# Re-interleaving of value projections with operand preparation in the layer-1 front phase (PLAN, its step loop and the values generator)

A Trainium2 kernel in Tile, reviewed for correctness before it was run.

## The reference

~~~python
import math
import jax, jax.numpy as jnp
from jax import lax
import numpy as np
D_MODEL = 1024
BATCH = 1
SEQ = 1024
DEPTH = 2
GRID_W = 64
HEAD_DIM = 64
BLOCK = 128
A_HEADS = 8
A_KV = 2
B_HEADS = 8
B_KV = 2
WINDOW = 128
C_HEADS = 16
NA_ROWS = 8
NA_COLS = 16
MEM_LEN = 256
M_HEADS = 4
M_HEAD_DIM = 128
MEM_W = M_HEADS * M_HEAD_DIM
REL_BUCKETS = 32
REL_MAX_DIST = 128
ROPE_THETA = 10000.0
EPS = 1e-6
MIX_EVEN = A_HEADS * HEAD_DIM + B_HEADS * HEAD_DIM + MEM_W
MIX_ODD = C_HEADS * HEAD_DIM + MEM_W
SPLIT_EVEN = [A_HEADS * HEAD_DIM, A_KV * HEAD_DIM, A_KV * HEAD_DIM,
              B_HEADS * HEAD_DIM, B_KV * HEAD_DIM, B_KV * HEAD_DIM,
              MEM_W, MIX_EVEN]
SPLIT_ODD = [C_HEADS * HEAD_DIM, C_HEADS * HEAD_DIM, C_HEADS * HEAD_DIM,
             MEM_W, MIX_ODD]
IN_EVEN = sum(SPLIT_EVEN)
IN_ODD = sum(SPLIT_ODD)
N_EVEN = (DEPTH + 1) // 2
N_ODD = DEPTH // 2
kernel_name = "hybrid_grid_encoder_block"
def rmsnorm(x, g):
    xf = x.astype(jnp.float32)
    y = xf * lax.rsqrt(jnp.mean(xf * xf, axis=-1, keepdims=True) + EPS)
    return (y * g.astype(jnp.float32)).astype(x.dtype)
def split_cols(z, sizes):
    offs = [int(v) for v in np.cumsum(sizes)[:-1]]
    return jnp.split(z, offs, axis=-1)
def _rotate_axis(xa, ang):
    x1, x2 = jnp.split(xa, 2, axis=-1)
    c = jnp.cos(ang)[None, :, None, :]
    s = jnp.sin(ang)[None, :, None, :]
    return jnp.concatenate([x1 * c - x2 * s, x1 * s + x2 * c], axis=-1)
def rope_2d(x, row, col):
    half = x.shape[-1] // 2
    nf = half // 2
    freqs = jnp.power(ROPE_THETA, -jnp.arange(nf, dtype=jnp.float32) / nf)
    xf = x.astype(jnp.float32)
    ang_r = row.astype(jnp.float32)[:, None] * freqs
    ang_c = col.astype(jnp.float32)[:, None] * freqs
    out = jnp.concatenate([_rotate_axis(xf[..., :half], ang_r),
                           _rotate_axis(xf[..., half:], ang_c)], axis=-1)
    return out.astype(x.dtype)
def t5_bucket(rel):
    nb = REL_BUCKETS // 2
    max_exact = nb // 2
    ret = jnp.where(rel > 0, nb, 0)
    n = jnp.abs(rel)
    nf = jnp.maximum(n, 1).astype(jnp.float32)
    large = max_exact + (jnp.log(nf / max_exact) / math.log(REL_MAX_DIST / max_exact)
                         * (nb - max_exact)).astype(jnp.int32)
    large = jnp.minimum(large, nb - 1)
    return ret + jnp.where(n < max_exact, n, large)
def global_gqa(q, k, v):
    B, S, Hq, dh = q.shape
    Hkv = k.shape[2]
    G = Hq // Hkv
    nb = S // BLOCK
    scale = dh ** -0.5
    qb = q.reshape(B, nb, BLOCK, Hkv, G, dh).transpose(1, 0, 2, 3, 4, 5)
    def one(qblk):
        s = jnp.einsum('bqkgd,bskd->bkgqs', qblk, k).astype(jnp.float32) * scale
        p = jax.nn.softmax(s, axis=-1).astype(v.dtype)
        return jnp.einsum('bkgqs,bskd->bqkgd', p, v)
    o = lax.map(one, qb)
    return o.transpose(1, 0, 2, 3, 4, 5).reshape(B, S, Hq * dh)
def window_gqa(q, k, v, sink, rel_bias):
    B, S, Hq, dh = q.shape
    Hkv = k.shape[2]
    G = Hq // Hkv
    nb = S // BLOCK
    span = BLOCK + 2 * WINDOW
    scale = dh ** -0.5
    kp = jnp.pad(k, ((0, 0), (WINDOW, WINDOW), (0, 0), (0, 0)))
    vp = jnp.pad(v, ((0, 0), (WINDOW, WINDOW), (0, 0), (0, 0)))
    qpos = jnp.arange(BLOCK)
    kpos = jnp.arange(span) - WINDOW
    rel = kpos[None, :] - qpos[:, None]
    band = jnp.abs(rel) <= WINDOW
    bias = rel_bias.astype(jnp.float32)[t5_bucket(rel)]
    bias = bias.transpose(2, 0, 1).reshape(Hkv, G, BLOCK, span)
    sk = sink.astype(jnp.float32).reshape(Hkv, G)[None, :, :, None, None]
    qb = q.reshape(B, nb, BLOCK, Hkv, G, dh).transpose(1, 0, 2, 3, 4, 5)
    def one(args):
        i, qblk = args
        start = i * BLOCK
        kb = lax.dynamic_slice_in_dim(kp, start, span, axis=1)
        vb = lax.dynamic_slice_in_dim(vp, start, span, axis=1)
        apos = start + kpos
        valid = band & (apos >= 0)[None, :] & (apos < S)[None, :]
        s = jnp.einsum('bqkgd,bskd->bkgqs', qblk, kb).astype(jnp.float32) * scale + bias
        s = jnp.where(valid, s, -jnp.inf)
        m = jnp.maximum(jnp.max(s, axis=-1, keepdims=True), sk)
        p = jnp.exp(s - m)
        denom = jnp.sum(p, axis=-1, keepdims=True) + jnp.exp(sk - m)
        return jnp.einsum('bkgqs,bskd->bqkgd', (p / denom).astype(v.dtype), vb)
    o = lax.map(one, (jnp.arange(nb), qb))
    return o.transpose(1, 0, 2, 3, 4, 5).reshape(B, S, Hq * dh)
def neighborhood_attn(q, k, v, rpb):
    B, S, H, dh = q.shape
    rows = S // GRID_W
    kr = min(NA_ROWS, rows)
    scale = dh ** -0.5
    qg = q.reshape(B, rows, GRID_W, H, dh)
    kg = k.reshape(B, rows, GRID_W, H, dh)
    vg = v.reshape(B, rows, GRID_W, H, dh)
    col = jnp.arange(GRID_W)
    cs = jnp.clip(col - NA_COLS // 2, 0, GRID_W - NA_COLS)
    colmask = (col[None, :] >= cs[:, None]) & (col[None, :] < cs[:, None] + NA_COLS)
    dc = jnp.clip(col[None, :] - col[:, None] + NA_COLS - 1, 0, 2 * NA_COLS - 2)
    rpb_cols = rpb.astype(jnp.float32)[:, :, dc]
    def one(r):
        rs = jnp.clip(r - kr // 2, 0, rows - kr)
        kblk = lax.dynamic_slice_in_dim(kg, rs, kr, axis=1)
        vblk = lax.dynamic_slice_in_dim(vg, rs, kr, axis=1)
        qblk = lax.dynamic_index_in_dim(qg, r, axis=1, keepdims=False)
        dr = rs + jnp.arange(kr) - r + NA_ROWS - 1
        bias = jnp.take(rpb_cols, dr, axis=1).transpose(0, 2, 1, 3)
        s = jnp.einsum('bqhd,bikhd->bhqik', qblk, kblk).astype(jnp.float32) * scale + bias
        s = jnp.where(colmask[:, None, :], s, -jnp.inf)
        p = jax.nn.softmax(s.reshape(B, H, GRID_W, kr * GRID_W), axis=-1)
        p = p.reshape(B, H, GRID_W, kr, GRID_W).astype(v.dtype)
        return jnp.einsum('bhqik,bikhd->bqhd', p, vblk)
    o = lax.map(one, jnp.arange(rows))
    return o.transpose(1, 0, 2, 3, 4).reshape(B, S, H * dh)
def memory_attn(q, mk, mv):
    B, S, Hm, dm = q.shape
    s = jnp.einsum('bshd,bmhd->bhsm', q, mk).astype(jnp.float32) * (dm ** -0.5)
    p = jax.nn.softmax(s, axis=-1).astype(mv.dtype)
    return jnp.einsum('bhsm,bmhd->bshd', p, mv).reshape(B, S, Hm * dm)
def setup_inputs(seed: int = 0) -> dict:
    key = jax.random.key(seed)
    ks = jax.random.split(key, 16)
    f32 = jnp.float32
    nrm = lambda k, shp: jax.random.normal(k, shp, dtype=f32)
    return {
        "x": nrm(ks[0], (BATCH, SEQ, D_MODEL)),
        "mem": nrm(ks[1], (BATCH, MEM_LEN, D_MODEL)),
        "norm_gain": 1.0 + 0.05 * nrm(ks[2], (DEPTH, D_MODEL)),
        "mem_norm_gain": 1.0 + 0.05 * nrm(ks[3], (D_MODEL,)),
        "w_in_even": nrm(ks[4], (N_EVEN, D_MODEL, IN_EVEN)) * D_MODEL ** -0.5,
        "w_out_even": nrm(ks[5], (N_EVEN, MIX_EVEN, D_MODEL)) * MIX_EVEN ** -0.5,
        "q_norm_a": 1.0 + 0.05 * nrm(ks[6], (N_EVEN, HEAD_DIM)),
        "k_norm_a": 1.0 + 0.05 * nrm(ks[7], (N_EVEN, HEAD_DIM)),
        "sink_b": 0.5 * nrm(ks[8], (N_EVEN, B_HEADS)),
        "rel_bias": 0.5 * nrm(ks[9], (REL_BUCKETS, B_HEADS)),
        "w_in_odd": nrm(ks[10], (N_ODD, D_MODEL, IN_ODD)) * D_MODEL ** -0.5,
        "w_out_odd": nrm(ks[11], (N_ODD, MIX_ODD, D_MODEL)) * MIX_ODD ** -0.5,
        "rpb_c": 0.5 * nrm(ks[12], (N_ODD, C_HEADS, 2 * NA_ROWS - 1, 2 * NA_COLS - 1)),
        "w_mem_kv": nrm(ks[13], (DEPTH, D_MODEL, 2 * MEM_W)) * D_MODEL ** -0.5,
        "final_norm_gain": 1.0 + 0.05 * nrm(ks[14], (D_MODEL,)),
    }
def reference(x, mem, norm_gain, mem_norm_gain, w_in_even, w_out_even, q_norm_a, k_norm_a,
              sink_b, rel_bias, w_in_odd, w_out_odd, rpb_c, w_mem_kv, final_norm_gain):
    B, S, _ = x.shape
    t = jnp.arange(S)
    grid_row = t // GRID_W
    grid_col = t % GRID_W
    memn = rmsnorm(mem, mem_norm_gain)
    Mlen = mem.shape[1]
    for l in range(DEPTH):
        h = rmsnorm(x, norm_gain[l])
        mk, mv = jnp.split(memn @ w_mem_kv[l], 2, axis=-1)
        mk = mk.reshape(B, Mlen, M_HEADS, M_HEAD_DIM)
        mv = mv.reshape(B, Mlen, M_HEADS, M_HEAD_DIM)
        if l % 2 == 0:
            e = l // 2
            qa, ka, va, qb, kb, vb, qm, gate = split_cols(h @ w_in_even[e], SPLIT_EVEN)
            qa = rope_2d(rmsnorm(qa.reshape(B, S, A_HEADS, HEAD_DIM), q_norm_a[e]), grid_row, grid_col)
            ka = rope_2d(rmsnorm(ka.reshape(B, S, A_KV, HEAD_DIM), k_norm_a[e]), grid_row, grid_col)
            ya = global_gqa(qa, ka, va.reshape(B, S, A_KV, HEAD_DIM))
            yb = window_gqa(qb.reshape(B, S, B_HEADS, HEAD_DIM),
                            kb.reshape(B, S, B_KV, HEAD_DIM),
                            vb.reshape(B, S, B_KV, HEAD_DIM), sink_b[e], rel_bias)
            ym = memory_attn(qm.reshape(B, S, M_HEADS, M_HEAD_DIM), mk, mv)
            y = jnp.concatenate([ya, yb, ym], axis=-1) * jax.nn.silu(gate)
            x = x + y @ w_out_even[e]
        else:
            o = l // 2
            qc, kc, vc, qm, gate = split_cols(h @ w_in_odd[o], SPLIT_ODD)
            yc = neighborhood_attn(qc.reshape(B, S, C_HEADS, HEAD_DIM),
                                   kc.reshape(B, S, C_HEADS, HEAD_DIM),
                                   vc.reshape(B, S, C_HEADS, HEAD_DIM), rpb_c[o])
            ym = memory_attn(qm.reshape(B, S, M_HEADS, M_HEAD_DIM), mk, mv)
            y = jnp.concatenate([yc, ym], axis=-1) * jax.nn.silu(gate)
            x = x + y @ w_out_odd[o]
    return rmsnorm(x, final_norm_gain)
_drawn_inputs = setup_inputs
def setup_inputs(seed=0):
    import zlib
    import numpy as np
    out = dict(_drawn_inputs(seed))
    spreads = {}
    factors = {'norm_gain': 5.645,
     'mem_norm_gain': 8.0,
     'q_norm_a': 8.0,
     'k_norm_a': 8.0,
     'sink_b': 8.0,
     'rel_bias': 3.356}
    for name, (base, spread) in spreads.items():
        noise = np.random.default_rng([zlib.crc32(name.encode()), seed]).standard_normal(out[name].shape)
        drawn = base * np.exp(spread * noise) if base else spread * noise
        out[name] = __import__('jax').numpy.asarray(drawn.astype(out[name].dtype))
    for name, factor in factors.items():
        out[name] = (out[name] * factor).astype(out[name].dtype)
    return out
~~~

## The kernel before

This version passed the check below.

Parts that the change does not touch are left out, as marked.

~~~python
from collections import deque
from contextlib import ExitStack, contextmanager, nullcontext
from itertools import chain
import concourse.bass as bass
import concourse.tile as tile
import numpy as np
from concourse import mybir
F32 = mybir.dt.float32
F32R = mybir.dt.float32r
I32 = mybir.dt.int32
AF = mybir.ActivationFunctionType
OP = mybir.AluOpType
AX = mybir.AxisListType
PSUM = bass.MemoryType.PSUM
DRAM = bass.MemoryType.DRAM
T = 1024
D = 1024
KT = 8
MEM = 256
EPS = 1e-6
NEG = -1e30
UNIT = 4
PLAN = "x.x.V2V2V2V1V2V2V2V1x2z2V1V1V1V1V1V1V1V1VVVVVVVVVVVVVVVVx2z2z2z2"
SLOT = 4150
STEP = 1930
E_QA, E_KA, E_VA, E_QB, E_KB, E_VB, E_QM, E_G = 0, 4, 5, 6, 10, 11, 12, 16
O_Q, O_K, O_V, O_QM, O_G = 0, 8, 16, 24, 28
AHEAD = {
    "prep": dict(w=40),
    "l0": dict(sink=300, score=20, exp=60, part=150, close=120),
    "out0": dict(w=300),
    "front": dict(w=100, norm=300, sink=20, evict=500),
    "l1": dict(first=300, sink=300, evict=300, exp=200, flip=-20, part=200, pv=-60, close=60),
    "out1": dict(sink=150),
}
ROWS = (8, 9, 10, 11, 0, 1, 2, 3, 4, 5, 6, 7)
OUT = (dict(y=(("q", "q", "k", "k", "va"), ("q", "q", "k", "k", "v"), ("H",) * 6, ("H",) * 6, ("q", "q", "k", "k", "va"),
               ("q", "q", "k", "k", "v"), ("q", "q", "k", "k", "va")),
            c=(("P", "P"), ("P", "P"), ("P", "P"), ("yb", "yb"))),
       dict(y=(("P", "P", "q", "q", "v"), ("k", "k", "k", "k", "q", "q"), ("H",) * 6, ("H",) * 6, ("P", "P", "q", "q", "v"),
               ("k", "k", "k", "k", "q", "q"), ("H",) * 6),
            c=(("H", "H"), ("H", "H"), ("mk", "sg"), ("yb", "yb"))))
TC = dict(schedule_with_timeline_sim=True)
class Pinned:
    def __init__(self, tc, engine):
        self.tc, self.engine = tc, engine
    def __getattr__(self, name):
        return lambda *a, **k: self.tc.keep_in_program_order(getattr(self.engine, name)(*a, **k))
class Trunk:
    def __init__(self, tc, io):
        self.tc = tc
        self.nc = tc.nc
        self.io = io
        self.n = 0
        self.bufs = {}
        self.pools = {}
        self.alias = {}
        self.raw = False
        self.later, self.waiting, self.copies = None, deque(), deque([], 8)
        self.pe, self.ready, self.due = self.nc.tensor, {}, 0
    def ahead(self, kind):
        n = self.offset.get(kind)
        return self.tc.high_priority(n) if n else nullcontext()
    def name(self, base):
        self.n += 1
        return f"{base}_{self.n}"
    def st(self, tag, shape, dtype=F32, bufs=None, pool=None):
        tag = self.alias.get(tag, tag)
        pool = pool or self.pools.get(tag) or self.ph
        return pool.tile(list(shape), dtype, name=self.name(tag), tag=tag, bufs=bufs or self.bufs.get(tag, 1))
    def ps(self, tag, shape=(128, 512)):
        return self.pp.tile(list(shape), F32, name=self.name(tag), tag="p_" + tag, bufs=self.bufs["p_" + tag])
    def tiny(self, n=16):
        return self.st("st", [128, n], pool=self.base, bufs=6)
    @contextmanager
    def phase(self, name, wsplit, side="left", **bufs):
        self.bufs = bufs
        self.wsplit = wsplit
        self.offset = AHEAD[name]
        with self.tc.tile_pool(name=name, bufs=1, reuse_waits="tile", side=side) as self.ph, \
                self.tc.tile_pool(name=name + "_ps", bufs=1, space=PSUM, reuse_waits="tile") as self.pp:
            yield
    def copy(self, out, in_, scale=1.0):
        return self.nc.scalar.activation(out, in_, AF.Copy, scale=scale)
    def split(self, h, l, src):
        self.copy(h, src)
        self.nc.vector.tensor_tensor(l, src, h, op=OP.subtract)
    def flip(self, outs_ins):
        for o, i in outs_ins:
            self.turned = self.fence = self.pe.transpose(o, i, self.ident)
    def wload(self, src, pin=False):
        raw = self.st("wraw", [128, UNIT * 128], pool=self.base, bufs=4)
        d = self.nc.sync.dma_start(raw, src)
        if pin:
            self.tc.keep_in_program_order(d)
        return raw
    def wunit(self, src, raw=None):
        with self.ahead("w"):
            return self.wparts(self.wload(src) if raw is None else raw)
    def wparts(self, raw):
        nc = self.nc
        h = self.st("wh", [128, UNIT, 128], F32R, pool=self.base, bufs=4)
        l = self.st("wl", [128, UNIT, 128], F32R, pool=self.base, bufs=4)
        hf, lf = (t.rearrange("p a b -> p (a b)") for t in (h, l))
        if self.wsplit[0] == "act":
            self.copy(hf, raw)
        else:
            nc.gpsimd.tensor_scalar(hf, raw, 1.0, 1.0, op0=OP.mult, op1=OP.mult)
        e = self.either() if self.wsplit[1] == "both" else nc.gpsimd if self.wsplit[1] == "pool" else nc.vector
        e.tensor_tensor(lf, raw, hf, op=OP.subtract)
        return h, l
    def project(self, w, nts, moving, cols, sinks, units=tuple(range(KT // UNIT)), acc=None, now=None):
        nc = self.nc
        acc = acc or [[self.ps("pj") for _ in cols] for _ in nts]
        now = now or units
        for u in now:
            ws = [self.wunit(w[nt, :, u * UNIT * 128:(u + 1) * UNIT * 128]) for nt in nts]
            for k in range(UNIT):
                for (h, l), row in zip(ws, acc):
                    for i, (s, m) in enumerate(((h, 0), (h, 1), (l, 0))):
                        for a, (c, n) in zip(row, cols):
                            self.last = nc.tensor.matmul(a[:, :n], s[:, k, :], moving(u * UNIT + k, c, n)[m],
                                             start=(u == units[0] and k == 0 and i == 0),
                                             stop=(u == units[-1] and k == UNIT - 1 and i == 2))
        if now[-1] == units[-1]:
            for row, sink in zip(acc, sinks):
                for a, (c, n) in zip(row, cols):
                    with self.ahead("sink"):
                        sink(a, c, n)
    def tokens(self, w, nt, sink, natural=False):
        nc = self.nc
        def moving(kt, c, n):
            if natural:
# ... lines 134 to 136 left out
        cols = [(0, 512), (512, 512)]
        steps = self.token_steps(w, nt, moving, cols, sink)
        if self.later is None:
            deque(steps, 0)
        else:
            self.later.append(steps)
    @contextmanager
    def put_off(self):
# ... lines 145 to 148 left out
    def lazily(self, call, then=lambda r: None):
        def run():
            self.later = deque()
            r = call()
            steps, self.later = self.later, None
            for t in steps:
                yield from t
            then(r)
        self.waiting.append(run())
    def pull(self, n=None):
        while self.waiting and n != 0:
            with self.tc.issue_after(self.fence.ins) if n else nullcontext():
                if next(self.waiting[0], self) is self:
                    self.waiting.popleft()
                elif n:
# ... lines 164 to 351 left out
    def jobs_of(self, w, nt):
# ... lines 353 to 355 left out
        def run():
            for raw, p in zip(raws, parts):
# ... lines 358 to 361 left out
                yield
        steps = run()
        self.jobs.append(steps)
        return steps
    def gated_steps(self, sg, y, yd, k):
        nc = self.nc
# ... lines 368 to 535 left out
    def window_pair(self, qs, ks, v, kv, h0, sink, y, pulls, side):
# ... lines 537 to 540 left out
        for g in range(4):
# ... lines 542 to 581 left out
            if g < 2:
                with self.tc.issue_after(normal.ins):
                    next(side, None)
            todo = [(b, c) for b in range(2) for c in range(spans[b][0], spans[b][1])]
            self.pull(pulls)
# ... lines 587 to 828 left out
    def global_pair(self, qs, ks, v, kv, y, side):
# ... lines 830 to 851 left out
        for i in range(2):
            for g in range(4):
                p = [pts[i, g, b] for b in range(2)]
                o = self.ps("pv")
                for c in range(0, 8, 2):
                    if c in (0, 4) and todo:
                        scores(*todo.pop(0))
                        with self.tc.issue_after(self.normal.ins):
                            next(side, None)
                    tr = self.ps("tr")
                    with self.ahead("flip"):
# ... lines 863 to 881 left out
    def near(self, made, load_q, load_v, gate, yd, fill):
# ... lines 883 to 888 left out
        def scores(n):
# ... lines 890 to 912 left out
            for jobs in (self.jobs, self.later_jobs):
                with self.tc.issue_after(normal.ins):
                    while jobs and next(jobs[0], self) is self:
                        jobs.popleft()
                    if jobs:
# ... lines 918 to 1064 left out
    def out_project(self, w, sd, yd, res, done, tags, banks, first, begun, last=False):
# ... lines 1066 to 1129 left out
        norm = done(c12 + c22, sums, 0, 512)
        next(norm)
        sums = []
        y = self.y_parts(yd, tags["y"][5], "y21")
        fence = None
        for i in range(4):
# ... lines 1136 to 1139 left out
            if i in (1, 2):
                with self.tc.issue_after(end.ins):
                    next(norm, None)
                fence = (self.last, self.turned)[i - 1]
            with self.ahead("sink"):
# ... lines 1145 to 1161 left out
    def finish(self, xs, sums, last, x3):
# ... lines 1163 to 1219 left out
        first = root(0)
        next(first)
        next(first)
        next(first)
        difference(p, cols[1])
        with tc.issue_after(end.ins):
# ... lines 1226 to 1228 left out
        one = scale(0)
        next(one)
        next(one)
        list(root(1))
        list(one)
        list(scale(1))
    def front(self, w, pairs, order, values, plan, x1, squares, dests):
# ... lines 1236 to 1243 left out
        def operands():
            with self.ahead("norm"):
                y = self.rstd_cols([squares], 1, 4)
            yield
            with self.ahead("norm"):
                rows = self.rows_of(y, 4)
            self.last = self.turned
            for kt, x in enumerate(b12 + b22):
                with self.ahead("norm"):
                    pinned.scalar_tensor_tensor(x, x, self.gain[:, 8 + kt:9 + kt], rows, op0=OP.mult, op1=OP.mult)
                yield from split(x, *(t[kt][:, 512:] for t in self.h))
            yield from differences(((b11, b12, b11, t1),))
            for op in sums_in_steps(first):
                yield
            yield from differences(((b11, b22, b11, t2), (b12, b22, b12, t3)))
            t4.extend([self.st("t4", [128, 512], F32R) for _ in range(2)] for _ in range(4))
            yield from differences(((b21, b11, b21, t4),))
            while low:
                low_part()
                yield
        low = deque()
        def low_part():
            with self.ahead("norm"):
                pinned.tensor_tensor(*low.popleft(), op=OP.subtract)
        def split(x, h, l):
            with self.ahead("norm"):
                self.copy(h, x)
            yield
            low.append((l, x, h))
            if len(low) > 2:
                low_part()
                yield
        def differences(ops):
            for dst, a, b, ts in ops:
                for k in range(4):
                    with self.ahead("norm"):
                        pinned.tensor_tensor(dst[k], a[k], b[k], op=OP.subtract)
                    yield from split(dst[k], *ts[k])
        def unit(raw, engine=None):
            with self.ahead("w"):
                return self.w_parts(raw, engine or v, UNIT)
        def product(bank, ws, b, start=True):
            for k in range(UNIT):
                for i, (s, m) in enumerate(((0, 0), (0, 1), (1, 0))):
                    self.last = nc.tensor.matmul(bank, ws[s][:, k, :], b[k][m], start=start and k + i == 0,
                                                 stop=k == UNIT - 1 and i == 2, skip_group_check=True)
        def end(nt, c, p, e=v):
            kind, dst = dests(nt)
            c = slice(512 * c, 512 * c + 512)
            if kind == "gate":
                t = self.st("vt", [128, 512])
                nc.scalar.activation(t, p, AF.Tanh, scale=0.5)
                e.scalar_tensor_tensor(p, t, 1.0, p, op0=OP.add, op1=OP.mult)
                nc.sync.dma_start(dst[:, c], p)
                return
            o = self.st("yb", [128, 2, 512], F32R)
            if kind == "mem":
                h, l = (o[:, i, :] for i in range(2))
                self.copy(h, p, 128.0 ** -0.5)
                nc.vector.scalar_tensor_tensor(l, p, 128.0 ** -0.5, h, op0=OP.mult, op1=OP.subtract)
                nc.sync.dma_start(dst[:, :, c].rearrange("i p n -> p i n"), o.bitcast(F32))
                return
            self.copy(o[:, 0, :], p, 0.125)
            nc.vector.scalar_tensor_tensor(o[:, 1, :], p, 0.125, o[:, 0, :], op0=OP.mult, op1=OP.subtract)
            for i in range(2):
                nc.sync.dma_start(dst[i].rearrange("(e p) n -> p e n", e=2)[:, :, c], o[64 * i:64 * i + 64].bitcast(F32))
        def plus(a, b, op=OP.add):
            nc.vector.tensor_tensor(a, a, b, op=op)
        def finish(x, z, n1, tag, e=v):
            with self.ahead("evict" if tag == "wq" else "sink"):
                c = self.st(tag, [128, 512])
                self.copy(c, z)
                e.tensor_tensor(c, c, x, op=OP.add)
                end(n1, 0, c, e)
        def raw(j):
            raw = [self.st("wq", [128, 512]) for _ in range(4)]
            with self.ahead("w"):
                for i, t in enumerate(raw):
                    nc.sync.dma_start(t, w[pairs[j][i // 2]][:, 512 * (i % 2):512 * (i % 2) + 512])
            return raw
        def sums_in_steps(ws):
            s1, a11, a12, a21, a22 = ws
            for o, a, b, op in ((s1, a21, a22, OP.add), (a21, a11, a21, OP.subtract), (a11, s1, a11, OP.subtract),
                                (a12, a12, a11, OP.subtract)):
                with self.ahead("w"):
                    (pinned if ws is first else v).tensor_tensor(o, a, b, op=op)
                yield
        def sums(ws):
            with self.ahead("w"):
                ws = [self.st("wraw", [128, 512], pool=self.base, bufs=4)] + ws
            list(sums_in_steps(ws))
            return ws
        first = [self.st("wq", [128, 512])] + raw(0)
        steps = operands()
        xs, parts = {}, deque()
        todo = deque((k, i) for k in "xz" for i in range(plan.count(k)))
        todo = deque((k, plan[:i].count(k)) for i, k in enumerate(plan) if k in "xz")
        products = deque(todo)
        def weights(e=pinned):
            if todo:
                k, j = todo.popleft()
                c = 512 * (k == "z")
                parts.append(unit(self.wload(w[pairs[j][0]][:, c:c + 512]), e))
        weights(v)
        weights(v)
        self.last = self.vec = None
        begun = 0
        for i, kind in enumerate(plan):
            if kind in "012345":
                for _ in range(int(kind)):
                    next(steps)
                continue
            with tc.issue_after(self.last.ins) if self.last else nullcontext():
                if kind == "V":
                    self.vec = pinned
                    if not begun:
                        next(values)
                        begun = 1
                    next(values, None)
                elif kind == ".":
                    next(steps)
                else:
                    k, j = products.popleft()
                    if kind == "x":
                        xs[j] = self.ps("x")
                        product(xs[j], parts.popleft(), of_h(0, 0))
                    else:
                        z = self.ps(("pv", "tr")[j % 2])
                        product(z, parts.popleft(), of_h(1, 0))
                    with tc.issue_after(self.squares.ins):
                        weights()
                    if kind == "z":
                        finish(xs[j], z, pairs[j][0], "wq", pinned)
        self.vec = v
        early = len(xs)
        for j in order:
            n1, n2 = pairs[j]
            if j:
                ws = raw(j)
            if j < early:
                x = xs[j]
            else:
                x, z = self.ps("x"), self.ps("pv")
                product(x, unit(ws[0]), of_h(0, 0))
                product(z, unit(ws[1]), of_h(1, 0))
                finish(x, z, n1, "P")
            ws = sums(ws) if j else first
            s1, a11, a12, a21, a22 = ws
            y, z = self.ps("y"), self.ps("pv" if j < early else "x")
            c22, c12, c21 = (self.st("P", [128, 512]) for _ in range(3))
            def more(n):
                for _ in range(n):
                    next(steps, None)
            product(y, unit(s1), t1)
            more(4)
            with self.ahead("evict"):
                self.copy(c22, y)
            u = unit(a11)
            more(4)
            product(x, u, t2, False)
            with self.ahead("evict"):
                self.copy(c12, x)
            product(y, unit(a12), of_h(1, 1), False)
            with self.ahead("sink"):
                plus(c12, y)
                end(n1, 1, c12)
            u = unit(a21)
            more(40)
            product(x, u, t3, False)
            with self.ahead("evict"):
                self.copy(c21, x)
            with self.ahead("sink"):
                plus(c22, x)
                end(n2, 1, c22)
            product(z, unit(a22), t4)
            with self.ahead("sink"):
                plus(c21, z, OP.subtract)
                end(n2, 0, c21)
    def build(self):
        nc, tc, io = self.nc, self.tc, self.io
        with ExitStack() as ctx:
            E = ctx.enter_context
            self.dr = E(tc.tile_pool(name="dr", bufs=1, space=DRAM))
            self.base = E(tc.tile_pool(name="base", bufs=1))
            self.hp = E(tc.tile_pool(name="hp", bufs=1))
            def new_h():
                self.h = [[self.st("H", [128, T], F32R, pool=self.hp, bufs=16) for _ in range(KT)] for _ in range(2)]
            self.ident = self.st("ident", [128, 128], pool=self.base)
            nc.scalar.dma_start(self.ident, io["c_ident"])
            self.gain = self.st("gain", [128, 32], pool=self.base)
            nc.scalar.dma_start(self.gain, io["gains"])
            self.inv_d = self.st("inv_d", [128, 1], pool=self.base)
            nc.vector.memset(self.inv_d, 1.0 / D)
            self.eps = self.st("eps", [128, 1], pool=self.base)
            nc.vector.memset(self.eps, EPS)
            def dram(n, name, shape=(128, T)):
                return [self.dr.tile(list(shape), F32, name=f"{name}{k}") for k in range(n)]
            yd = [dram(12, f"y{i}_", (128, 5, 512)) for i in range(2)]
            sd = [dram(4, f"s{i}_", (128, 4, 768)) for i in range(2)]
            vd = dram(4, "v", (2, 128, 8, 256))
            self.turn = False
            self.side_tag, self.hold = "bias", None
            self.vec = nc.vector
            kvd = dram(2, "kv", (4, 128, 4, MEM))
            x1d = dram(8, "x1_")
            qd = self.dr.tile([4, 2, 128, T], F32, name="qa")
            qd = [qd] + [qd[k] for k in range(1, 4)]
            we, wo = io["w_e"], io["w_o"]
            new_h()
            qk = E(ExitStack())
            early = qk.enter_context(tc.tile_pool(name="qk", bufs=1, reuse_waits="tile"))
            self.bufs = dict(q=4, k=4)
            ka = [[self.st("k", [128, T], F32R, pool=early) for _ in range(2)] for _ in range(2)]
            mem_h = [self.st("q", [128, 4, MEM], F32R, pool=early) for _ in range(2)]
            qa = [self.st("q", [128, T], F32R, pool=early) for _ in range(2)]
            va = self.st("va", [128, 8, 2, 128], F32R, pool=early)
            self.rows = self.st("rows", [128, T], pool=early)
            self.rs, self.rm = (self.st(t, [128, 8], pool=self.base) for t in ("rs", "rm"))
            self.e2 = self.st("e2", [128, 2, 8], pool=early)
            self.rs_m = self.st("rs_m", [128, 2], pool=early)
            self.rows_m = self.st("rows_m", [128, MEM], pool=early)
            with self.phase("prep", ("act", "dve"), "right", p_pj=5, p_tr=3, rp=2, so=4, x=6, xt=3, rt1=2, rt2=1, rqn=1,
                            rss=3, ah=4, al=4, xv=3, xp=2, q=4, k=4):
                self.pools = {"q": early}
                with tc.tile_pool(name="start", bufs=1, reuse_waits="tile", side="right") as self.xp:
                    mq = self.project_a(qa, ka, va, qd, mem_h, kvd)
            mid = E(ExitStack())
            shared = mid.enter_context(tc.tile_pool(name="mid", bufs=1, reuse_waits="tile", side="right"))
            with self.phase("l0", ("pool", "pool"), q=4, k=4, mk=1, va=1, v=1, P=6, ph=3, pl=3, sg=2, yb=2, bt=1, vt=1, bias=1,
                            p_sa=2, p_tr=2, p_pv=1, p_pj=1):
                self.pools = {"q": early, "k": early, "va": early, "P": shared, "yb": shared}
                self.raw = True
                self.pulls = 0, 2
                first, begun = self.even(we, ka, qa, va, mq, qd, kvd[0], yd[0], sd[0], sd[1])
                self.raw = False
                rows1 = self.st("rows1", [128, 512], pool=self.base)
                x1 = []
                def done(xs, sums, c0, n):
                    x1.extend(xs)
                    if c0 == 0:
                        new_h()
                    for kt in range(KT):
                        nc.sync.dma_start(x1d[kt][:, c0:c0 + n], xs[kt // 2][:, kt % 2, :])
                    if c0:
                        self.squares = nc.vector.tensor_tensor(rows1, sums[0], sums[1], op=OP.add)
                    else:
                        yield
                        y = self.rstd_cols(sums, 2, 4)
                        yield
                        rows = self.rows_of(y, 4)
                        for kt in range(KT):
                            self.norm_split(xs[kt // 2][:, kt % 2, :], rows, 8 + kt, self.h[0][kt][:, :n],
                                            self.h[1][kt][:, :n])
                self.offset = AHEAD["out0"]
                sa = [self.ps("sa", (128, 2, 512)) for _ in range(2)]
                tr = [self.ps("tr") for _ in range(2)]
                x = begun + [sa[0][:, 0, :], sa[1][:, 0, :], tr[1]]
                y = [tr[0], self.ps("pv"), sa[0][:, 1, :], sa[1][:, 1, :]]
                self.out_project(io["w_oe"], sd[0], yd[0], io["xT"], done, OUT[0], (x, y), first, 1)
            qk.close()
            gd, mqd, qd = dram(12, "g"), dram(4, "mq", (2, 128, T)), dram(8, "qc", (2, 128, T))
            with self.phase("front", ("act", "dve"), t1=8, t2=8, t3=8, t4=8, wq=8, vt=2, P=6, yb=2, p_x=5, p_y=1, p_pv=1, p_tr=1):
                self.pools = {"P": shared, "yb": shared}
                def dests(nt):
                    if nt >= O_G:
                        return "gate", gd[nt - O_G]
                    return ("mem", mqd[nt - O_QM]) if nt >= O_QM else ("q", qd[nt])
                pairs = [(n, n + 1) for n in (O_G + 8, O_G + 10, O_G, O_G + 2, O_QM, O_QM + 2, O_Q, O_Q + 2, O_Q + 4, O_Q + 6)]
                def values():
                    a, b = (self.values_of_two(wo[O_V + 2 * i:O_V + 2 * i + 2], vd[i], t, ("y", "pv"), "vt", 4, nc.vector)
                            for i, t in enumerate(("t4", "t3")))
                    yield next(a)
                    yield next(a)
                    next(b)
                    yield from a
                    yield from b
                v2 = values()
                self.front(wo, pairs, (0, 1, 2, 4, 5, 6, 7, 8, 9, 3), v2, PLAN, x1, rows1, dests)
            self.pools = {}
            mid.close()
            self.alias = {"P": "k"}
            with self.phase("l1", ("pool", "pool"), q=4, k=8, v=2, pn=7, ph=3, pl=3, sg=1, yb=2, bt=1, vt=3, bm=2,
                            p_s=2, p_tr=2, p_pv=2, p_pj=2):
                first, begun = self.odd(wo, kvd[1], yd[1], vd, mqd, qd, gd)
                def done(xs, sums, c0, n):
                    gains = [self.gain[:, 24 + kt:25 + kt] for kt in range(KT)]
                    for kt in range(2):
                        x = xs[kt // 2][:, kt % 2, :]
                        nc.gpsimd.tensor_scalar(x, x, gains[kt], 1.0, op0=OP.mult, op1=OP.mult)
                    yield
                    y = self.rstd_cols(sums, len(sums), n // 128, self.inv_sqrt)
                    yield
                    rows = self.rows_of(y, n // 128)
                    rows_sb = self.st("vt", [128, 512])[:, :n]
                    self.copy(rows_sb, rows)
                    for p in (0, 1, 2, 3):
                        x = xs[p]
                        for i in range(2):
                            o = x[:, i, :]
                            if p == 0:
                                nc.gpsimd.tensor_tensor(o, o, rows_sb, op=OP.mult)
                            else:
                                nc.vector.scalar_tensor_tensor(o, o, gains[2 * p + i], rows, op0=OP.mult, op1=OP.mult)
                        nc.sync.dma_start(io["out"][2 * p:2 * p + 2, :, c0:c0 + n].rearrange("k p t -> p k t"), x)
                self.offset = AHEAD["out1"]
                x = begun + [self.ps("s") for _ in range(2)]
                y = [self.ps(t) for t in ("tr", "tr", "pv", "pv")]
                self.out_project(io["w_oo"], sd[1], yd[1], x1d, done, OUT[1], (x, y), first, 2, last=True)
    def even(self, w, ka, qa, va, mq, qd, kvd, yd, sd, sd2):
        nc = self.nc
        kvm = self.load("mk", kvd[0], (128, 4, MEM))
        sink = self.st("sink", [128, 8])
        nc.scalar.dma_start(sink, self.io["sink_b"].to_broadcast([128, 8]))
        nc.vector.tensor_scalar(sink, sink, -1.0, None, op0=OP.mult)
        side = chain(*(self.weight_sums(self.io[k], d, nc.gpsimd) for k, d in (("w_oe", sd), ("w_oo", sd2))))
        for j in range(4):
            kv = j // 2
            y = self.st("yb", [128, T])
            if j:
                qa = [self.load("q", qd[j][i]) for i in range(2)]
            with self.put_off():
                sg = [self.gate(w, E_G + k) for k in (j, 8 + j)]
                if j < 3:
                    next_mq = self.mem_q(w, E_QM + j + 1, tag=("v", "q")[j % 2])
                else:
                    qb = self.q_pair(w, E_QB, True)
            self.global_pair(qa, ka[kv], va, kv, y, side)
            self.gated_rows(sg[0], j, y, yd)
            if j == 3:
                kb = self.k_pair(w, E_KB, True)
            y = self.mem_att(mq, kvm)
            if j < 3:
                kvm = self.load("mk", kvd[j + 1], (128, 4, MEM))
                mq = next_mq
            else:
                vb = self.v_pair(w, E_VB, True)
            self.gated_rows(sg[1], 8 + j, y, yd)
        self.side_tag = "mk"
        for j in range(4):
            y = self.st("yb", [128, T])
            with self.put_off():
                if j < 3:
                    next_qb = self.q_pair(w, E_QB + j + 1, True)
                if j < 2:
                    sg = self.gate(w, E_G + 4 + j)
            if j == 3:
                first = self.y_parts(yd, OUT[0]["y"][0], "y11")
                begun = []
                self.lazily(lambda: self.gate(w, E_G + 6), lambda sg: self.gated_rows(sg, 6, y6, yd))
                self.lazily(lambda: self.gate(w, E_G + 7), sgs.append)
                self.waiting.append(self.begin_out(self.io["w_oe"], first, begun))
                self.pull(10)
            self.window_pair(qb, kb[j // 2], vb, j // 2, 2 * j, sink, y, 1 if j == 2 else 2, side)
            self.pull()
            if j < 2:
                self.gated_rows(sg, 4 + j, y, yd)
            elif j == 2:
                y6, sgs = y, []
            qb = next_qb
        self.gated_rows(sgs[0], 7, y, yd)
        return first, begun
    def odd(self, w, kvd, yd, vd, mqd, qd, gd):
        nc, tc = self.nc, self.tc
        self.pe = Pinned(tc, nc.tensor)
        def gate(k, tag="sg"):
            sg = self.st(tag, [128, T])
            nc.sync.dma_start(sg, gd[k])
            return sg
        def load_q(j):
            return [self.load("q", qd[O_Q + j][i]) for i in range(2)]
        def load_v(j):
            return self.load("v", vd[j // 2][j % 2], (128, 8, 256)).rearrange("p b (h d) -> p b h d", h=2)
        with self.ahead("first"):
            kvm = {0: self.load("k", kvd[0], (128, 4, MEM))}
            load = lambda n: self.load("q", mqd[n // 2][:, :, n % 2 * 512:n % 2 * 512 + 512].rearrange("i p n -> p i n"), (128, 2, 512))
            qs = deque(load(n) for n in range(2))
        made, first, begun = {}, [], []
        def operands():
            if not first:
                first.extend(self.y_parts(yd, OUT[1]["y"][0], "y11"))
        made["first"] = operands
        def keys(j):
            self.later = deque()
            made[f"k{j}"] = self.k_pair(w, O_K + j)
            steps, self.later = self.later, None
            return steps[0]
        of_two = lambda k, tag, pieces: self.values_of_two(w[O_V + k:O_V + k + 2], vd[k // 2], tag, ("pj",), "vt", pieces, nc.vector)
        half = lambda k, c: (O_G + k, self.gate_out(w, O_G + k, gd[k], [(c, 512)]))
        def work():
            a, b = of_two(4, "v", 1), of_two(6, "k", 2)
            g = self.gate_out(w, O_G + 4, gd[4])
            now = next(g)
            next(a)
            yield now
            yield from g
            next(b)
            yield from a
            self.ready[O_K] = self.units(w, O_K)
            yield from b
            k = keys(0)
            now = next(k)
            self.ready[O_K + 1] = self.units(w, O_K + 1)
            yield now
# ... lines 1647 to 1653 left out
            begin = self.begin_out(self.io["w_oo"], first, begun, 2)
            for i, (_, steps) in enumerate(todo):
                deque(coming, 0)
                now = next(steps)
                if i + 1 < len(todo):
                    coming = self.jobs_of(w, todo[i + 1][0])
                yield now
                for k, now in enumerate(steps):
                    if i == 0 and k == 6:
                        made["open"] = True
                    if i == len(todo) - 1 and k == 4:
                        next(begin)
                    yield now
            made["first"]()
# ... lines 1668 to 1670 left out
        def fill(cols):
            self.due += cols
            while self.due > 0:
                n = next(todo, None)
                if n is None:
                    return
# ... lines 1677 to 1729 left out
_HALVES = np.arange(64).reshape(2, 2, 16).transpose(1, 0, 2).reshape(-1)
# ... lines 1731 to 1798 left out
def kernel(**inputs):
# ... lines 1800 to 1803 left out
    io = {k: nc.dram_tensor(k, v.shape, mybir.dt.from_np(v.dtype), kind="ExternalInput").ap() for k, v in arrays.items()}
    io["out"] = nc.dram_tensor("out", (8, 128, T), F32, kind="ExternalOutput").ap()
# ... lines 1806 to 1813 left out
~~~

## The change

The front phase fills the tensor engine with value-projection steps while the vector and scalar engines normalise the second token half and build the Strassen-style operands t1 to t4. The change runs the first-half steps of both value generators first, since they need only the token half that is ready, and takes their second halves afterwards. More operand steps are spread between the value steps, so that most of the preparation is done before the main product loop. `next(steps, None)` lets the plan ask for more steps than the generator has.

~~~diff
--- before.py
+++ after.py
@@ -19,9 +19,9 @@
 MEM = 256
 EPS = 1e-6
 NEG = -1e30
 UNIT = 4
-PLAN = "x.x.V2V2V2V1V2V2V2V1x2z2V1V1V1V1V1V1V1V1VVVVVVVVVVVVVVVVx2z2z2z2"
+PLAN = "x.x.V2V2V2V1V2V2V2V1V2V2V2V1x2z2V2V2V2V1V1V1V1V1V1V1V1V1V1V1V1V1V1V1V1V1x2z2z2z2"
 SLOT = 4150
 STEP = 1930
 E_QA, E_KA, E_VA, E_QB, E_KB, E_VB, E_QM, E_G = 0, 4, 5, 6, 10, 11, 12, 16
 O_Q, O_K, O_V, O_QM, O_G = 0, 8, 16, 24, 28
@@ -1350,9 +1350,9 @@
         begun = 0
         for i, kind in enumerate(plan):
             if kind in "012345":
                 for _ in range(int(kind)):
-                    next(steps)
+                    next(steps, None)
                 continue
             with tc.issue_after(self.last.ins) if self.last else nullcontext():
                 if kind == "V":
                     self.vec = pinned
@@ -1512,10 +1512,12 @@
                 def values():
                     a, b = (self.values_of_two(wo[O_V + 2 * i:O_V + 2 * i + 2], vd[i], t, ("y", "pv"), "vt", 4, nc.vector)
                             for i, t in enumerate(("t4", "t3")))
                     yield next(a)
-                    yield next(a)
-                    next(b)
+                    for i, g in enumerate((a,) * 8 + (b,) * 8):
+                        yield next(g)
+                        if i == 1:
+                            next(b)
                     yield from a
                     yield from b
                 v2 = values()
                 self.front(wo, pairs, (0, 1, 2, 4, 5, 6, 7, 8, 9, 3), v2, PLAN, x1, rows1, dests)
~~~

## The check

The check is the build for the chip, then a run in the instruction-level simulator with its race detector on. The run must end, and the outputs must be finite and agree with the reference within bounds. The ways it can end:

A. it passes
B. a data race: two accesses to the same memory (SBUF, PSUM or DRAM) that nothing orders, a PSUM bank conflict among them
C. a semaphore race: a wait that different increments can meet, or an increment or clear that is not ordered with a wait and can change what the wait sees
D. deadlock or hang: instructions wait on each other for ever, whether the build finds the cycle, the simulator stops, or the run times out
E. NaN or inf turns up in an output or on the way
F. wrong values: finite, but they differ from the reference by more than the check allows
G. a read of memory that was never written or still holds another tile's data, or an access out of bounds
H. the build refuses the kernel: no space, an operand or instruction that the hardware rules do not allow, or a check of the builder such as low-precision accumulation
I. the chip stops the program with an error

## The review, before the run

**Counting the operand steps.** `operands()` yields 53 times.
- Step 1 is the rstd. Steps 2–15 are the eight `split` calls on h, where `low` lags by two.
- Steps 16–23 build t1, and 24–27 are `sums_in_steps(first)`.
- Steps 28–35 build t2, 36–43 t3, 44–51 t4, and 52–53 drain `low`.

The new plan asks for more than 53. `next(steps, None)` covers that, and the later `more(...)` calls already tolerate an exhausted generator. Safe.

**Second half of h.** Its last low part (kt 7) is written at step 19. The first second-half value step is a's ninth, the 17th V. By then 2 + 21 + 4 + 7 = 34 steps have run. No stale or unwritten read of h.

**PSUM banks.** The values use "y" and "pv", one buffer each. The inserted `x2z2` takes "pv" between b's 4th and 5th steps. With two steps per token block, that is a block boundary. Safe.

**t4 slots.** Generator a holds its weights under tag "t4". The t4 operands are first written at step 44, after a's 16th step (the 24th V). Safe.

**t3 slots: the place that deserves the least trust.** Generator b is built with tag "t3" and `pieces` 4. Two column tiles of 8×128 give 2048 columns, so hi and lo at 512 columns each make 8 tiles. The phase has `t3=8`, so b's weights fill the tag until b's last matmuls. The operands t3 (4 × hi/lo) need those same slots, and their first write is step 36.

In the old plan, 28 steps ran before b's sixteen V. The final `x2z2z2z2` brought the total to exactly 36, so t3 was first written after b had finished.

In the new plan:
- After b's 8th step (V16): 34 steps.
- V17 (a9) → 35, and V18 (a10) → 36. The ACT copy into `t3[0][0]` is traced here.
- V23 (a15) → 41. `low_part()` is traced for `t3[0]`: `pinned.tensor_tensor(*low.popleft(), op=OP.subtract)`.
- V24 is a16, and V25 onward is b9 to b16.

The ACT copy is not pinned and could simply wait. The subtract at step 41 is pinned on VectorE. It needs the hi tile from that copy and a "t3" slot for the lo tile. Neither can exist until b's weight tiles are released, which is after b's last token block (b15/b16).

The value steps run with `self.vec = pinned`. The body of `values_of_two` is not shown, but its last argument, `nc.vector`, matches the engine that `w_parts` takes, so `self.vec` is most likely the eviction engine. A lo value needs a subtract from PSUM; the Trainium skill's PSUM page excludes GpSimd from PSUM, which leaves VectorE. The evictions for a16 and b9–b16 are therefore pinned behind the step-41 subtract.

Second-half b has four token blocks over two single-buffer banks. Its later blocks cannot start until earlier ones are evicted. The cycle is: pinned `low_part(t3[0])` → t3 slot release → b15/b16 matmuls → "y"/"pv" bank free → pinned eviction → `low_part(t3[0])`. Nothing breaks it, and the slot scheduler meets it at build time.

**V count.** The values need 32 V, because nothing drains `values` after the plan. The new tail sits close to that bound. A shortfall of one would leave part of `vd[1]` unwritten and later loaded. That would show only in simulation, after the build.

**Other points.**
- `next(b)` now comes one V later, still well before b's first product.
- `first` is complete at step 27, before the main loop uses it.
- Arithmetic, dtypes and accumulation flags are unchanged.
- Cross-engine ordering is left to Tile, so races are unlikely.

The residual doubt is whether the hidden eviction really uses `self.vec`. If it were unpinned, the scheduler could move it ahead and t3 would merely be late.

Chances: A 13%, B 1%, C 1%, D 76%, E 2%, F 2%, G 3%, H 2%, I 0%.

Forecast: D.

## The result

The version deadlocked.

~~~text
DeadlockException: Deadlock detected!
Tile H_3537_16304 (needed by I-16312, InstDMACopy from kernel.py::1085) is waiting for a slot of tag 'H' of pool 'hp' (bufs=16); all of that tag's slots are held by H_1838_8866, H_1839_8867, H_1840_8868, H_1841_8869, H_1842_8870, H_1843_8871, H_1844_8872, H_1845_8873, H_1846_8874, H_1847_8875, H_1848_8876, H_1849_8877, H_1850_8878, H_1851_8879, H_1852_8880, H_1853_8881.
Tile wh_2062_10134 (needed by I-10136, InstActivation from kernel.py::84) is waiting for a slot of tag 'wh' of pool 'base' (bufs=4); all of that tag's slots are held by wh_2010_9679, wh_2014_9700, wh_2043_10056, wh_2047_10077.
Tile t3_1942_9318 (needed by I-9808, InstActivation from kernel.py::84) is waiting for a slot of tag 't3' of pool 'front' (bufs=8); all of that tag's slots are held by t3_1988_9469, t3_1989_9470, t3_1990_9471, t3_1991_9472, t3_1992_9473, t3_1993_9474, t3_1994_9475, t3_1995_9476.
Tile pv_2038_9978 (needed by I-9979, InstMatmult from kernel.py::321) is waiting for a slot of tag 'p_pv' of pool 'front_ps' (bufs=1); all of that tag's slots are held by pv_2024_9844.
If the tiles on a line above must be live at the same time, raise bufs= for their tag or give some of them another tag.
  line 1808, in kernel: with tile.TileContext(nc, **TC) as tc:
~~~

## The repair

A later version passed the same check. Against the failing version:

~~~diff
--- before.py
+++ after.py
@@ -14,19 +14,19 @@
 PSUM = bass.MemoryType.PSUM
 DRAM = bass.MemoryType.DRAM
 T = 1024
 D = 1024
 KT = 8
 MEM = 256
 EPS = 1e-6
 NEG = -1e30
 UNIT = 4
-PLAN = "x.x.V2V2V2V1V2V2V2V1V2V2V2V1x2z2V2V2V2V1V1V1V1V1V1V1V1V1V1V1V1V1V1V1V1V1x2z2z2z2"
+PLAN = "x.x.V2V2V2V1V2V2V2V1V2V2V2V1V2V2V2V1x2z2V1V1V1V1V1V1VVV1V1V1V1V1V1V1V1x2z2z2z2"
 SLOT = 4150
 STEP = 1930
 E_QA, E_KA, E_VA, E_QB, E_KB, E_VB, E_QM, E_G = 0, 4, 5, 6, 10, 11, 12, 16
 O_Q, O_K, O_V, O_QM, O_G = 0, 8, 16, 24, 28
 AHEAD = {
     "prep": dict(w=40),
     "l0": dict(sink=300, score=20, exp=60, part=150, close=120),
     "out0": dict(w=300),
     "front": dict(w=100, norm=300, sink=20, evict=500),
@@ -1233,35 +1233,37 @@
         list(one)
         list(scale(1))
     def front(self, w, pairs, order, values, plan, x1, squares, dests):
         nc, tc = self.nc, self.tc
         b11, b21, b12, b22 = ([t[:, i, :] for t in x1[2 * k:2 * k + 2] for i in range(2)] for k in range(4))
         def of_h(r, c):
             return [tuple(t[4 * r + k][:, 512 * c:512 * c + 512] for t in self.h) for k in range(4)]
         v = nc.vector
         pinned = Pinned(tc, v)
-        t1, t2, t3 = ([[self.st(t, [128, 512], F32R) for _ in range(2)] for _ in range(4)] for t in ("t1", "t2", "t3"))
-        t4 = []
+        t1, t2 = ([[self.st(t, [128, 512], F32R) for _ in range(2)] for _ in range(4)] for t in ("t1", "t2"))
+        t3, t4 = [], []
         def operands():
             with self.ahead("norm"):
                 y = self.rstd_cols([squares], 1, 4)
             yield
             with self.ahead("norm"):
                 rows = self.rows_of(y, 4)
             self.last = self.turned
             for kt, x in enumerate(b12 + b22):
                 with self.ahead("norm"):
                     pinned.scalar_tensor_tensor(x, x, self.gain[:, 8 + kt:9 + kt], rows, op0=OP.mult, op1=OP.mult)
                 yield from split(x, *(t[kt][:, 512:] for t in self.h))
             yield from differences(((b11, b12, b11, t1),))
             for op in sums_in_steps(first):
                 yield
-            yield from differences(((b11, b22, b11, t2), (b12, b22, b12, t3)))
+            yield from differences(((b11, b22, b11, t2),))
+            t3.extend([self.st("t3", [128, 512], F32R) for _ in range(2)] for _ in range(4))
+            yield from differences(((b12, b22, b12, t3),))
             t4.extend([self.st("t4", [128, 512], F32R) for _ in range(2)] for _ in range(4))
             yield from differences(((b21, b11, b21, t4),))
             while low:
                 low_part()
                 yield
         low = deque()
         def low_part():
             with self.ahead("norm"):
                 pinned.tensor_tensor(*low.popleft(), op=OP.subtract)
@@ -1355,19 +1357,19 @@
                 continue
             with tc.issue_after(self.last.ins) if self.last else nullcontext():
                 if kind == "V":
                     self.vec = pinned
                     if not begun:
                         next(values)
                         begun = 1
                     next(values, None)
                 elif kind == ".":
-                    next(steps)
+                    next(steps, None)
                 else:
                     k, j = products.popleft()
                     if kind == "x":
                         xs[j] = self.ps("x")
                         product(xs[j], parts.popleft(), of_h(0, 0))
                     else:
                         z = self.ps(("pv", "tr")[j % 2])
                         product(z, parts.popleft(), of_h(1, 0))
                     with tc.issue_after(self.squares.ins):
@@ -1505,19 +1507,19 @@
             with self.phase("front", ("act", "dve"), t1=8, t2=8, t3=8, t4=8, wq=8, vt=2, P=6, yb=2, p_x=5, p_y=1, p_pv=1, p_tr=1):
                 self.pools = {"P": shared, "yb": shared}
                 def dests(nt):
                     if nt >= O_G:
                         return "gate", gd[nt - O_G]
                     return ("mem", mqd[nt - O_QM]) if nt >= O_QM else ("q", qd[nt])
                 pairs = [(n, n + 1) for n in (O_G + 8, O_G + 10, O_G, O_G + 2, O_QM, O_QM + 2, O_Q, O_Q + 2, O_Q + 4, O_Q + 6)]
                 def values():
                     a, b = (self.values_of_two(wo[O_V + 2 * i:O_V + 2 * i + 2], vd[i], t, ("y", "pv"), "vt", 4, nc.vector)
-                            for i, t in enumerate(("t4", "t3")))
+                            for i, t in enumerate(("t3", "t4")))
                     yield next(a)
                     for i, g in enumerate((a,) * 8 + (b,) * 8):
                         yield next(g)
                         if i == 1:
                             next(b)
                     yield from a
                     yield from b
                 v2 = values()
                 self.front(wo, pairs, (0, 1, 2, 4, 5, 6, 7, 8, 9, 3), v2, PLAN, x1, rows1, dests)
~~~

## Which parts matter

Each of these was run through the same check:

- only the part of the repair at lines 23 to 23 (from `PLAN = "x.x.V2V2V2V1V2V2V2V1V2V2V2V1x2z2V2V2V2V1V1V1V1V1V1V1V1V1V1V1V1`) of the failing version: passed the check
- only the part of the repair at lines 1242 to 1243 (from `t1, t2, t3 = ([[self.st(t, [128, 512], F32R) for _ in range(2)] for _ `) of the failing version: was refused by the build ("IndexError: list index out of range /   line 1523, in build: self.front(wo, pairs, (0, 1, 2, 4, 5, 6, 7, 8, 9, 3), v2, PLAN, x1, rows1, dests) /   line 1354, in front: next(steps, None)")
- only the part of the repair at lines 1258 to 1258 (from `yield from differences(((b11, b22, b11, t2), (b12, b22, b12, t3)))`) of the failing version: deadlocked, as before
- only the part of the repair at lines 1364 to 1364 (from `next(steps)`) of the failing version: deadlocked, as before
- only the part of the repair at lines 1514 to 1514 (from `for i, t in enumerate(("t4", "t3")))`) of the failing version: passed the check

## Why

The fault is an order in the trace. It lies in the new `PLAN` together with the tags in `enumerate(("t4", "t3"))` and the added `for i, g in enumerate((a,) * 8 + (b,) * 8):`.

**Code order.**
- `next(b)` runs at the third V and takes tag "t3" for generator b's eight weight tiles. They must be t3_1988 to t3_1995, the eight holders.
- The operand tiles t3, among them t3_1942, are created at the top of `front`. A tile gets its slot only at its first write.
- Their first writer is the ACT copy at step 36. The plan gives 2 + 21 + 4 + 7 = 34 steps by V16, so step 36 follows V18.
- Step 41 follows V23. It traces `low_part()` for `t3[0]`, a pinned VectorE subtract that reads the tile of step 36.
- V24 is a's last step. V25 to V32 are b's second half.

The holders therefore come first, and the copy (I-9808) waits for them. Weights are read in every token block, so they are released in b's last block, each after its last matmul there.

**What stops b.** The wh tiles date the stuck bank. `weights` loads a part eight times: twice at the start, then at x, x, x, z, x and z; at the last two z `todo` is empty. The four held wh tiles are calls five to eight. Call six (wh_2014_9700) belongs to the z after V12, and call seven (wh_2043_10056) to the x after V32.

If the last number of a tile name counts instructions, 356 of them lie between these two tiles, which is just under 18 for each of V13 to V32. That puts I-9808 after V18, pv_2024_9844 near the start of V21 and pv_2038_9978 near the start of V29. The estimate fits a "pv" bank that is opened for four V and holds two token blocks of 256 columns.

Then pv_2024 is a's last bank, evicted no earlier than V24. That is after step 41 in the trace. If the eviction is pinned, the cycle closes:
- a's pv eviction waits behind the subtract for `t3[0]`;
- the subtract waits for the copy, and the copy for a t3 slot;
- the slot waits for b's last matmuls, and those wait for the pv bank.

The wh and H lines of the message are later work queued behind this.

**The repair.** Two parts each pass alone.
- The `PLAN` line leaves step 36 after V18 but moves step 41 behind V25. By then a's last eviction has been traced. b's matmuls find y and pv free and release the t3 slots, and what waits for the subtract is b's evictions, which those matmuls do not need.
- The tag swap gives a's weights t3. a's matmuls need no bank that is freed after step 41, so t3 is free after V24. b's weights hold t4, whose first dependent pinned subtract is step 49, after V31 in the failing plan. b's last bank is open by then.

Each cuts the cycle; neither silences the check.

**No part in it.**
- `next(steps, None)` for "." deadlocked as before. Both dots come at the start, when steps remain.
- The late `t3.extend` alone also deadlocked. It appends rows that `ts[k]` never reads.
- The lines that make `t3` an empty list alone gave the IndexError, because nothing filled it. These two parts together without a cure were not run. Since slots go by first write, they should change nothing.

**Not settled.** The body of `values_of_two` is left out, so the pinned eviction and two token blocks per bank are inferred from the runs and the instruction numbers.

## On a chip

Nothing reached a chip, since the build stopped with `DeadlockException`. The cycle is one of real slot reuse and forced order, so a program built with it could be expected to hang; the Trainium skill's "Debugging Trainium Hangs" page names an unsatisfiable set of dependencies as a cause. No chip run is shown.

## The review in hindsight

The letter and the contested tag were right. What decided it was setting b's weights (`t3=8`, filled at `next(b)`) against the operands' first write at step 36, and then finding the first pinned reader at step 41, after V23.

One link was wrong: "Second-half b has four token blocks over two single-buffer banks. Its later blocks cannot start until earlier ones are evicted." This assumed one token block per bank. A block is two column tiles of 128, or 256 fp32, half a 2 KiB bank. Two blocks per bank were therefore possible; the lines that would settle it are left out.

The link matters. By that reasoning the plan-only repair would still deadlock, because step 41 follows V25 there with seven b steps to come. It passed. The review did list a16 among the blocked evictions, and by the account above that is the one that closes the cycle.

## What to carry to other kernels

When work is re-interleaved, find for each tag with two users the first write of the second user and the last read of the first. Then find the first in-order instruction that depends on that write. A late slot need not be fatal: in the plan-only run the copy is traced at the same place, after V18 with b's second half still to come, and the check passed. Check whether a bank or slot that the first user still needs is freed behind that in-order instruction. Moving the instruction, or giving the tag to the user that finishes earlier, each cured it here.
